# A change to a kernel

A Trainium2 kernel in Tile. Each change is traced through the code before it is run; then its result is given, and at the end why.

## The inputs

From the reference program:

~~~python
D_MODEL = 2048
BATCH = 1
SEQ = 256
DEPTH = 2
CHUNK = 64
PE_DIM = 256
EPS = 1e-6
RNN_WIDTH = 2048
RNN_BLOCKS = 16
RNN_BLOCK = 128
CONV_WIDTH = 4
LRU_C = 8.0
ATT_HEADS = 16
HEAD_DIM = 128
KV_HEADS = 4
ATT_WIDTH = 2048
KV_WIDTH = 512
IDX_HEADS = 16
IDX_DIM = 64
TOPK_MAX = 256
Q_BLOCK = 128
N_BUCKETS = 32
MAX_DISTANCE = 128
SG_CHUNK = 128
SG_GROUPS = 16
SG_GROUP = 128
SG_WIDTH = 2048
EVEN_SPLITS = (RNN_WIDTH, RNN_WIDTH, ATT_WIDTH, KV_WIDTH, KV_WIDTH, ATT_WIDTH, IDX_HEADS * IDX_DIM, IDX_DIM, IDX_HEADS)
EVEN_IN = 2 * RNN_WIDTH + 2 * ATT_WIDTH + 2 * KV_WIDTH + IDX_HEADS * IDX_DIM + IDX_DIM + IDX_HEADS
ODD_IN = 3 * SG_WIDTH
N_EVEN = (DEPTH + 1) // 2
N_ODD = DEPTH // 2
kernel_name = 'hybrid_rglru_dsa_sgu_trunk'
_first_inputs = setup_inputs
~~~

The reference program's inputs, by name, type and shape:

~~~text
x: float32 [1, 256, 2048]
p: float32 [2, 1, 256, 256]
norm_gain: float32 [2, 2048]
rel_bias: float32 [32, 16]
even_w_in: float32 [1, 2048, 10320]
conv_w: float32 [1, 4, 2048]
conv_b: float32 [1, 2048]
lru_w_r: float32 [1, 16, 128, 128]
lru_b_r: float32 [1, 16, 128]
lru_w_i: float32 [1, 16, 128, 128]
lru_b_i: float32 [1, 16, 128]
lru_lambda: float32 [1, 2048]
q_norm: float32 [1, 128]
k_norm: float32 [1, 128]
even_w_out: float32 [1, 4096, 2048]
odd_w_in: float32 [1, 2048, 6144]
sg_ln_g: float32 [1, 2048]
sg_ln_b: float32 [1, 2048]
sg_w_s: float32 [1, 16, 128, 128]
sg_b_s: float32 [1, 16, 128]
odd_w_out: float32 [1, 2048, 2048]
pe_w: float32 [2, 256, 2048]
pe_gate_norm: float32 [2, 2048]
pe_w_gate: float32 [2, 2048, 2048]
~~~

## The kernel

This version passes the check below. Parts that the changes do not touch are left out, as marked.

~~~python
from collections import deque
from contextlib import ExitStack
import concourse.bass as bass
import concourse.tile as tile
from concourse import mybir
from concourse._compat import with_exitstack
import concourse._compat as _compat
def _quiet(msg, *args, **kwargs):
    pass
_compat.warn_once_per_call_stack = _quiet
_compat.log.warn_once_per_call_stack = _quiet
bass.log.warn_once_per_call_stack = _quiet
F32 = mybir.dt.float32
F32R = mybir.dt.float32r
AF = mybir.ActivationFunctionType
OP = mybir.AluOpType
AX = mybir.AxisListType
PSUM = bass.MemoryType.PSUM
DRAM = bass.MemoryType.DRAM
T = 256
D = 2048
KT = 16
PAIRS = 8
H = 16
KV = 4
IH = 16
EPS = 1e-6
IDX_SCALE = (64 ** -0.5) * (16 ** -0.5)
NEG = -1e30
OUT_OF_RANGE = -3.0e38
TAKEN = -3.4e38
TAKEN_ABOVE = -3.39e38
GELU_C = 0.7978845608028654
GELU_A = 0.044715
C_NG = 0
C_PG = 32
C_CW = 64
C_CB = 128
C_BR = 144
C_BI = 160
C_LAM = 176
C_QN = 192
C_KN = 193
C_ALL = 194
N_BUCKET_COLS = 384
PAIRED = ('o',)
HALVES = ('g0', 'y', 'g1')
O_PAIRS = 2
LOADS_AHEAD = 5
AHEAD = 3
class Kept(list):
    pass
class Chunk:
    def __init__(self, ap, cols, mm, half=False):
        self.ap, self.cols, self.mm, self.half = ap, cols, mm, half
        self.prev = self.next = self.raw = self.hl = None
        self.spawn = []
    def follows(self, prev):
        self.prev = prev
        if prev is not None:
            prev.next = self
class Trunk:
    def __init__(self, ctx, tc, a):
        self.tc, self.nc, self.a = tc, tc.nc, a
        pool = lambda name, bufs, **k: ctx.enter_context(tc.tile_pool(name=name, bufs=bufs, **k))
        self.const = pool("const", 1)
        self.small = pool("small", 4)
        self.wraw = pool("wraw", 14)
        self.whl = pool("whl", 5)
        self.buf = pool("buf", 52)
        self.ps = pool("ps", 8, space=PSUM)
        self.dram = pool("dram", 1, space=DRAM)
        self.chunks = []
        self.bg = []
        self.n = 0
        self.done = set()
    def name(self, s):
        self.n += 1
        return f"{s}{self.n}"
    def t(self, shape=(128, 512), dt=F32, name="t"):
        return self.buf.tile(list(shape), dt, tag="b", name=self.name(name))
    def sm(self, shape, name="s"):
        return self.small.tile(shape, F32, tag="s" + "x".join(map(str, shape)), name=self.name(name))
    def kept(self, shape, name="c"):
        return self.const.tile(list(shape), F32, name=self.name(name))
    def pa(self, name="pa"):
        return self.ps.tile([128, 512], F32, tag="a", name=self.name(name))
    def pg(self, name="pg"):
        return self.ps.tile([128, 512], F32, tag="a", name=self.name(name))
    def spawn(self, gen, delay=0):
        self.bg.append([delay, gen])
    def advance(self):
        for e in list(self.bg):
            if e[0] > 0:
                e[0] -= 1
                continue
            try:
                step = next(e[1])
                e[0] = (step or 1) - 1
            except StopIteration:
                self.bg.remove(e)
    def until(self, *keys):
        while not all(k in self.done for k in keys):
            yield
    def wl(self):
        i = self.wnext
        self.wnext += 1
        return [self.a["w"][i, :, o:o + 1024] for o in (0, 1024)]
    def issue_load(self, j):
        c = self.chunks[j]
        if c.prev is None:
            c.raw = self.wraw.tile([128, 1024], F32, tag="raw", name=self.name("raw"))
            self.nc.sync.dma_start(c.raw[:, :c.cols], c.ap)
    def issue_split(self, j):
        nc = self.nc
        c = self.chunks[j]
        raw = c.raw[:, :c.cols]
        hi = self.whl.tile([128, 1024], F32R, tag="hi", name=self.name("hi"))
        lo = self.whl.tile([128, 1024], F32R, tag="lo", name=self.name("lo"))
        nc.scalar.activation(hi[:, :c.cols], raw, AF.Copy)
        self.last_lo = nc.vector.tensor_tensor(lo[:, :c.cols], raw, hi[:, :c.cols].bitcast(F32), op=OP.subtract)
        c.hl = (hi, lo)
        if c.next is not None:
            c.next.raw = c.raw
            nc.gpsimd.dma_start(c.raw, c.next.ap, accum_op=OP.add)
    def feed(self, j, ahead=AHEAD):
        while self.next_split < len(self.chunks) and self.next_split <= j + ahead:
            while self.next_load < len(self.chunks) and self.next_load <= self.next_split + LOADS_AHEAD:
                self.issue_load(self.next_load)
                self.next_load += 1
            self.issue_split(self.next_split)
            self.next_split += 1
    def unit(self, aps, acts, post, n=512, nk=KT, bank=None, order=None):
        st = {}
        bank = bank or self.pg
        order = order or list(range(nk // 2))
        def mm(c):
            def f(hi, lo):
                if c == order[0]:
                    st["ps"] = [bank(), bank()]
                xs = acts()
                for t in range(2):
                    ts = slice(t * 128, (t + 1) * 128)
                    ps = st["ps"][t][:, :n]
                    for k in range(2):
                        kt = c * 2 + k
                        xh, xl = xs[kt // 2]
                        wh, wl = hi[:, k * n:(k + 1) * n], lo[:, k * n:(k + 1) * n]
                        xh, xl = xh[:, kt % 2, ts], xl[:, kt % 2, ts]
                        self.nc.tensor.matmul(ps, xh, wh, start=(c == order[0] and k == 0), stop=False)
                        self.nc.tensor.matmul(ps, xh, wl, start=False, stop=False)
                        self.last_mm = self.nc.tensor.matmul(ps, xl, wh, start=False, stop=(c == order[-1] and k == 1))
                if c == order[-1]:
                    post(st["ps"])
            return f
        return [Chunk(aps[c], 2 * n, mm(c)) for c in order]
    def wunit(self, acts, post, order=None):
        return self.unit(sum((self.wl() for _ in range(4)), []), acts, post, order=order)
    def put(self, *lists):
        for x in lists:
            self.chunks += x
    def spair(self, p, acts, sums, post, order=(0, 1, 2, 3)):
        nc = self.nc
        blk = lambda b, c: self.a["w7"][p, b, c]
        st = {}
        x = lambda par, t: lambda j, i: acts()[j][i][:, par, t * 128:(t + 1) * 128]
        z = lambda n: lambda j, i: sums()[j][i][:, n]
        def first(b):
            if st.get(b) is None:
                st[b] = self.pg(b)
                return True
            return False
        def mm(b, a, c):
            def f(hi, lo):
                new = first(b)
                for k in range(2):
                    j = 2 * c + k
                    wh, wl = hi[:, k * 512:(k + 1) * 512], lo[:, k * 512:(k + 1) * 512]
                    ah, al = a(j, 0), a(j, 1)
                    nc.tensor.matmul(st[b], ah, wh, start=new and k == 0, stop=False, skip_group_check=True)
                    nc.tensor.matmul(st[b], al, wh, start=False, stop=False, skip_group_check=True)
                    self.last_mm = nc.tensor.matmul(st[b], ah, wl, start=False, stop=(c == order[3] and k == 1),
                                                    skip_group_check=True)
                if c == order[3]:
                    after[b].pop(0)()
            return f
        def z_p1():
            st["p1"] = self.t(name="p1")
            nc.scalar.activation(st["p1"], st["Z"], AF.Copy)
        def z_p2():
            st["c11"] = self.t(name="c11")
            nc.scalar.activation(st["c11"], st["Z"], AF.Copy)
        def v_p5():
            st["c22"] = self.t(name="c22")
            nc.vector.tensor_tensor(st["c22"], st["V"], st["p1"], op=OP.add)
        def u_p6():
            st["c12"] = self.t(name="c12")
            nc.vector.tensor_tensor(st["c12"], st["U"], st["p1"], op=OP.add)
        def v_p3():
            nc.vector.scalar_tensor_tensor(st["c12"], st["V"], -1.0, st["c12"], op0=OP.mult, op1=OP.subtract)
        def u_p7():
            nc.vector.scalar_tensor_tensor(st["c22"], st["U"], -1.0, st["c22"], op0=OP.mult, op1=OP.subtract)
            post[1](Kept([st["c12"], st["c22"]]))
        def u_p4():
            nc.vector.tensor_tensor(st["p1"], st["U"], st["p1"], op=OP.add)
            post[0](Kept([st["c11"], st["p1"]]))
        after = {"Z": [z_p1, z_p2], "V": [v_p5, v_p3], "U": [u_p6, u_p7, u_p4]}
        out, chains = [], {}
        for b, w, chain, a in (("Z", 0, 0, x(0, 0)), ("V", 1, 0, z(1)), ("Z", 2, 1, x(1, 0)), ("U", 3, 0, z(2)),
                               ("V", 3, 2, z(3)), ("U", 1, 2, z(0)), ("U", 2, 0, x(1, 1))):
            for i, c in enumerate(order):
                q = Chunk(blk(w, c), 1024, mm(b, a, c), half=i % 2 == 0)
                q.follows(chains.get((chain, c)))
                chains[chain, c] = q
                out.append(q)
        return out
    def half_pair(self, p, acts, sums, st, post):
        nc = self.nc
        x = lambda par, t: lambda j, i: acts()[j][i][:, par, t * 128:(t + 1) * 128]
        z = lambda n: lambda j, i: sums()[j][i][:, n]
        def mm(b, a, c, new, then):
            def f(hi, lo):
                if new and c == 0:
                    st[b] = self.pg(b)
                for k in range(2):
                    wh, wl = hi[:, k * 512:(k + 1) * 512], lo[:, k * 512:(k + 1) * 512]
                    ah, al = a(2 * c + k, 0), a(2 * c + k, 1)
                    nc.tensor.matmul(st[b], ah, wh, start=new and c == 0 and k == 0, stop=False, skip_group_check=True)
                    nc.tensor.matmul(st[b], al, wh, start=False, stop=False, skip_group_check=True)
                    self.last_mm = nc.tensor.matmul(st[b], ah, wl, start=False, stop=(c == 1 and k == 1),
                                                    skip_group_check=True)
                if c == 1:
                    then()
            return f
        def copy(o, b):
            def f():
                st[o] = self.t(name=o)
                nc.scalar.activation(st[o], st[b], AF.Copy)
            return f
        def add(o, b, q):
            def f():
                st[o] = self.t(name=o)
                nc.vector.tensor_tensor(st[o], st[b], st[q], op=OP.add)
            return f
        def neg(o, b):
            nc.vector.scalar_tensor_tensor(st[o], st[b], -1.0, st[o], op0=OP.mult, op1=OP.subtract)
        def p6():
            add("c12", "U", "c22")()
            neg("c12", "p3")
        def done(i, o0, o1):
            hs = st["h%d" % i]
            for h, o in zip(hs, (o0, o1)):
                nc.vector.tensor_tensor(h, h, st[o], op=OP.add)
            post[i](Kept(hs))
        def p7():
            neg("c22", "U")
            done(1, "c12", "c22")
        def p4():
            add("c21", "U", "p1")()
            done(0, "c11", "c21")
        out, chains = [], {}
        for b, w, chain, a, new, then in (
                ("Z", 0, 0, x(0, 0), True, copy("p1", "Z")), ("W", 3, 2, z(3), True, copy("p3", "W")),
                ("V", 1, 0, z(1), True, add("c22", "V", "p1")), ("Z", 2, 1, x(1, 0), False, copy("c11", "Z")),
                ("U", 3, 0, z(2), True, p6), ("U", 1, 2, z(0), False, p7), ("U", 2, 0, x(1, 1), False, p4)):
            for c in range(2):
                q = Chunk(self.a["w7h"][p, w, c], 1024, mm(b, a, c, new, then), half=c == 0)
                q.follows(chains.get((chain, c)))
                chains[chain, c] = q
                out.append(q)
        return out
    def half_stage(self, key, prev, acts, task, *args, before=None, lead=4, tail=3):
        pre = (lambda c: before(c)) if before else (lambda c: [])
        st = {}
        def rest(i):
            def f(ps):
                st["h%d" % i] = []
                for t in range(2):
                    h = self.t(name="h")
                    self.nc.scalar.activation(h, ps[t], AF.Copy)
                    st["h%d" % i].append(h)
            aps = [None] * 4 + self.wl() + self.wl()
            return self.unit(aps, acts, f, order=[4, 5, 6, 7])
        full = lambda c: pre(c) + self.wunit(acts, self.post(task, c, *args))
        cs = full(2) + rest(1) + rest(0) + full(3)
        ss = self.half_pair(HALVES.index(key), acts, lambda: self.ssum[key], st,
                            [self.post(task, c, *args) for c in (0, 1)])
        ss = ss[:10] + pre(1) + [None, None] + ss[10:12] + pre(0) + [None, None] + ss[12:]
        self.put(cs[:lead])
        cs = cs[lead:]
        n = len(ss) - ss.count(None)
        free = len(cs) - tail - ss.count(None)
        due = 0
        for q in ss:
            if q is None:
                self.chunks.append(cs.pop(0))
                continue
            self.chunks.append(q)
            due += free
            while due >= n:
                due -= n
                self.chunks.append(cs.pop(0))
        self.chunks += cs
    def zip(self, cs, pairs, tail=0, extra=((), ())):
        cs, ss = list(cs), []
        for i, p in enumerate(pairs):
            last = i + 1 == len(pairs)
            ss += p[0 if i == 0 else 4:20]
            ss += [None, *extra[0], *p[20:24], *extra[1]] if last and extra[0] else p[20:24]
            ss += ([None] * (2 if extra[1] else 3) if last else pairs[i + 1][:4]) + p[24:]
        n = len(ss) - ss.count(None)
        free = len(cs) - tail - ss.count(None)
        out, due = [], 0
        for q in ss:
            if q is None:
                out.append(cs.pop(0))
                continue
            out.append(q)
            due += free
            if due >= n:
                due -= n
                out.append(cs.pop(0))
        self.chunks += out + cs
    def sums(self, src, g):
        nc = self.nc
        xe = self.t([128, T], name="xe")
        nc.scalar.activation(xe, src[:, 0], AF.Copy, scale=g[0])
        a11, a21 = xe[:, 0:128], xe[:, 128:256]
        a12, a22 = src[:, 1, 0:128], src[:, 1, 128:256]
        s = self.t([128, 4, 128], name="s")
        nc.vector.scalar_tensor_tensor(s[:, 1], a22, g[1], a21, op0=OP.mult, op1=OP.subtract)
        nc.vector.tensor_tensor(s[:, 0], a11, a21, op=OP.subtract)
        nc.vector.scalar_tensor_tensor(s[:, 3], a12, g[1], a11, op0=OP.mult, op1=OP.subtract)
        nc.vector.scalar_tensor_tensor(s[:, 2], s[:, 1], -1.0, a11, op0=OP.mult, op1=OP.subtract)
        nc.vector.tensor_tensor(s[:, 3], s[:, 1], s[:, 3], op=OP.subtract)
        return s
    def split(self, src, gain=None, scale=None):
        nc = self.nc
        hi = self.t(src.shape, F32R, "xh")
        lo = self.t(src.shape, F32R, "xl")
        if gain is not None:
            for s in range(2):
                g = gain[:, s:s + 1]
                nc.scalar.activation(hi[:, s], src[:, s], AF.Copy, scale=g)
                nc.vector.scalar_tensor_tensor(lo[:, s], src[:, s], g, hi[:, s].bitcast(F32),
                                               op0=OP.mult, op1=OP.subtract)
        elif scale is not None:
            nc.scalar.activation(hi, src, AF.Copy, scale=scale)
            nc.vector.scalar_tensor_tensor(lo, src, scale, hi.bitcast(F32), op0=OP.mult, op1=OP.subtract)
        else:
            nc.scalar.activation(hi, src, AF.Copy)
            nc.vector.tensor_tensor(lo, src, hi.bitcast(F32), op=OP.subtract)
        return hi, lo
    def fm(self, a0, a1, name="fm"):
        pt = self.pa(name)
        with self.tc.issue_after(self.last_mm.ins):
            for k in range(2):
                for t, x in ((0, a0), (1, a1)):
                    self.nc.tensor.transpose(pt[:, k * T + t * 128:k * T + (t + 1) * 128],
                                             x[:, k * 128:(k + 1) * 128], self.ident)
        return pt.rearrange("p (a b) -> p a b", a=2)
    def rms(self, ss, key):
        nc = self.nc
        m = self.sm([128, 2])
        nc.vector.tensor_reduce(m, ss, axis=AX.X, op=OP.add)
        nc.vector.tensor_scalar(m, m, 1.0 / D, EPS, op0=OP.mult, op1=OP.add)
        r = self.kept([128, 4], "r" + key)
        nc.gpsimd.tensor_tensor(r[:, 0:2], m, self.mhalf[:, 0:2], op=OP.pow)
        nc.gpsimd.tensor_scalar(r[:, 2:4], r[:, 0:2], 0.5, None, op0=OP.mult)
        self.r[key] = r
        self.done.add("r" + key)
    def rt(self, key, t):
        return self.r[key][:, t:t + 1]
    def rth(self, key, t):
        return self.r[key][:, 2 + t:3 + t]
    def consts(self):
        nc, a = self.nc, self.a
        self.cols = self.kept([128, C_ALL], "cols")
        nc.sync.dma_start(self.cols, a["cols"])
        self.ident = self.kept([128, 128], "ident")
        nc.gpsimd.dma_start(self.ident, a["ident"])
        self.mhalf = self.kept([128, 8], "mhalf")
        nc.gpsimd.memset(self.mhalf, -0.5)
        warm = self.kept([128, 8], "warm")
        nc.scalar.activation(warm, self.mhalf, AF.Tanh)
        self.r = {}
    def bias_table(self):
        nc, a = self.nc, self.a
        rel = self.kept([32, H], "rel")
        nc.gpsimd.dma_start(rel, a["rel_bias"])
        oh = self.kept([32, N_BUCKET_COLS], "oh")
        nc.gpsimd.dma_start(oh, a["onehot"])
        yield 4
        ps = self.pa("bt")
        with self.tc.issue_after(self.last_mm.ins):
            nc.tensor.matmul(ps[:H, :N_BUCKET_COLS], rel, oh, start=True, stop=True)
        sb = self.kept([H, N_BUCKET_COLS], "bt")
        nc.scalar.activation(sb, ps[:H, :N_BUCKET_COLS], AF.Copy)
        bd = self.bias_d = self.dram.tile([H, 128, 512], F32, name="bias_d")
        yield
        nc.scalar.dma_start(bass.AP(tensor=bd.tensor, offset=bd.offset, ap=[[128 * 512, H], [513, 128], [1, 383]]),
                            sb[:, None, :383].to_broadcast([H, 128, 383]))
        self.done.add("bias")
    def lru_params(self):
        nc = self.nc
        lam = self.cols[:, C_LAM:C_LAM + 16]
        sm = lambda: self.kept([128, 16], "lp")
        ab, e, w, w2, acc, den = sm(), sm(), sm(), sm(), sm(), sm()
        self.sp2, self.spm4 = sm(), sm()
        self.hbr, self.hbi = sm(), sm()
        nc.vector.scalar_tensor_tensor(ab, lam, -1.0, lam, op0=OP.mult, op1=OP.max)
        nc.vector.tensor_scalar(self.hbr, self.cols[:, C_BR:C_BR + 16], 0.5, None, op0=OP.mult)
        nc.vector.tensor_scalar(self.hbi, self.cols[:, C_BI:C_BI + 16], 0.5, None, op0=OP.mult)
        nc.scalar.activation(e, ab, AF.Exp, scale=-1.0)
# ... lines 415 to 515 left out
    def evac(self, ps, key, name):
        out = []
        for t in range(2):
            x = ps[t] if isinstance(ps, Kept) else self.t(name=name)
            self.nc.scalar.activation(x, ps[t], AF.Copy, scale=self.rt(key, t))
            out.append(x)
        return out
    def head_sums(self, xs, ss):
        sq = self.t([128, 128], name="sq")
        for t in range(2):
            for h in range(4):
                x = xs[t][:, h * 128:(h + 1) * 128]
                self.nc.vector.scalar_tensor_tensor(sq, x, 1.0, x, op0=OP.mult, op1=OP.mult, accum_out=ss[:, t, h:h + 1])
    def flat(self, x):
        return x.rearrange("p a b -> p (a b)")
# ... lines 531 to 556 left out
    def v_task(self, ps):
        self.v = self.evac(ps, "x", "v")
        self.done.add("v")
        yield
    def q_task(self, g, ps):
        nc = self.nc
        qs = self.evac(ps, "x", "q")
# ... lines 564 to 578 left out
        for p in range(2):
            self.spawn(self.head_pair(g, p, qT[p]), 0)
            yield 5
    def head_pair(self, g, p, qT):
# ... lines 583 to 600 left out
        yield
        parts = ((0, 256, 1), (256, 384, 0))
        mx = self.sm([128, 4])
        sm = self.sm([128, 4])
        for h in range(2):
            l = self.t([128, 384], name="L")
            for i, (c0, c1, t) in enumerate(parts):
                x = 2 * i + h
                nc.vector.scalar_tensor_tensor(l[:, c0:c1], lg[h][:, c0:c1], self.rq[g][:, t, 2 * p + h:2 * p + h + 1],
                                               bm[h][:, c0:c1], op0=OP.mult, op1=OP.add)
                nc.vector.tensor_reduce(mx[:, x:x + 1], l[:, c0:c1], axis=AX.X, op=OP.max, negate=True)
            L.append(l)
            yield
        for h in range(2):
            for i, (c0, c1, t) in enumerate(parts):
                x = 2 * i + h
                nc.scalar.activation(L[h][:, c0:c1], L[h][:, c0:c1], AF.Exp, bias=mx[:, x:x + 1],
# ... lines 618 to 633 left out
        for h in range(2):
# ... lines 635 to 637 left out
            nc.tensor.matmul(po[:, o1:o1 + 128], PT[h][:, 256:384], self.v[1][:, kv], start=False, stop=True)
        yield from self.until(f"gb{g}")
        y = self.t(name="yb")
        for h in range(2):
# ... lines 642 to 647 left out
        yield
        self.yb[2 * g + p] = self.split(self.fm(y[:, 0:T], y[:, T:2 * T], "ybt"))
        yield
    def gb_task(self, g, ps):
        nc = self.nc
        out = []
        for t in range(2):
            th = self.t(name="gb")
            nc.scalar.activation(th, ps[t], AF.Tanh, scale=self.rth("x", t))
            nc.vector.scalar_tensor_tensor(th, th, 1.0, ps[t], op0=OP.add, op1=OP.mult)
            out.append(th)
        self.sgb[g] = out
        self.done.add(f"gb{g}")
        yield
    def ga_task(self, c, ps):
        nc = self.nc
        xs = self.evac(ps, "x", "ga")
        out = []
        for t in range(2):
            th = self.t(name="th")
            nc.scalar.activation(th, ps[t], AF.Tanh, scale=self.rth("x", t))
            nc.vector.scalar_tensor_tensor(th, th, 1.0, xs[t], op0=OP.add, op1=OP.mult)
            out.append(th)
        yield
# ... lines 672 to 676 left out
    def xa_task(self, c, ps):
        nc = self.nc
        xs = self.evac(ps, "x", "xa")
        yield 2
        st = [None, None]
        for p in range(2):
            o = p * T
            xa = self.fm(xs[0][:, o:o + T], xs[1][:, o:o + T], "xat")
            yield from self.lru_gates(2 * c + p, xa, st, p)
        yield
        for a0, d, ti in st:
            nc.scalar.activation(d, d, AF.Sqrt)
        for a0, d, ti in st:
            nc.gpsimd.tensor_tensor(d, d, ti, op=OP.mult)
        yield 2
        for p, (a0, d, ti) in enumerate(st):
            j = 2 * c + p
            h = self.t([128, 2, T], name="hs")
            for s in range(2):
                nc.vector.tensor_tensor_scan(h[:, s], a0[:, s], d[:, s], 0.0, op0=OP.mult, op1=OP.add)
            yield from self.until(f"ga{j}")
            nc.vector.scalar_tensor_tensor(h, h, 0.5, self.sga.pop(j), op0=OP.mult, op1=OP.mult)
            yield
            self.ya[j] = self.split(h)
    def lru_gates(self, j, xa, st, p):
        nc = self.nc
        col = lambda c: self.cols[:, c:c + 1]
        w = self.t([128, 4, 128], name="lw")
        nc.gpsimd.dma_start(w, self.a["lru_w"][j])
        xc = self.t([128, 2, T], name="xc")
        for s in range(2):
            f = 2 * j + s
            nc.scalar.activation(xc[:, s], xa[:, s], AF.Identity, bias=col(C_CB + f), scale=col(C_CW + 48 + f))
        for s in range(2):
            f = 2 * j + s
            for k in (1, 2, 3):
                nc.vector.scalar_tensor_tensor(xc[:, s, k:], xa[:, s, :T - k], col(C_CW + (3 - k) * 16 + f),
                                               xc[:, s, k:], op0=OP.mult, op1=OP.add)
        wh, wl = self.split(w)
        yield
        xh, xl = self.split(xc)
        yield 2
        th = []
        for gate, b in ((0, self.hbr), (1, self.hbi)):
            pg = self.pa("gate")
            x = self.t([128, 2, T], name="tg")
            for s in range(2):
                g, o = gate * 2 + s, pg[:, s * T:(s + 1) * T]
                nc.tensor.matmul(o, wh[:, g], xh[:, s], start=True, stop=False)
                nc.tensor.matmul(o, wh[:, g], xl[:, s], start=False, stop=False)
                nc.tensor.matmul(o, wl[:, g], xh[:, s], start=False, stop=True)
            for s in range(2):
                f = 2 * j + s
                nc.scalar.activation(x[:, s], pg[:, s * T:(s + 1) * T], AF.Tanh, bias=b[:, f:f + 1], scale=0.5)
            th.append(x)
        yield
        tr, ti = th
        d = self.t([128, 2, T], name="tt")
        a0 = self.t([128, 2, T], name="a0")
        for s in range(2):
            f = 2 * j + s
            nc.scalar.activation(d[:, s], tr[:, s], AF.Tanh, bias=self.sp2[:, f:f + 1], scale=self.sp2[:, f:f + 1])
            nc.scalar.activation(a0[:, s], tr[:, s], AF.Exp, bias=self.spm4[:, f:f + 1], scale=self.spm4[:, f:f + 1])
        nc.vector.scalar_tensor_tensor(ti, ti, 1.0, xc, op0=OP.add, op1=OP.mult)
        yield
        nc.vector.scalar_tensor_tensor(d, a0, 1.0, d, op0=OP.add, op1=OP.mult)
        nc.vector.tensor_scalar(a0, d, -1.0, 1.0, op0=OP.mult, op1=OP.add)
        nc.vector.scalar_tensor_tensor(d, d, 2.0, d, op0=OP.subtract, op1=OP.mult)
        nc.vector.tensor_scalar(d, d, 0.0, -0.25, op0=OP.min, op1=OP.mult)
        st[p] = (a0, d, ti)
    def squares(self, h, key, c, t):
        if key not in self.ss:
            self.ss[key] = self.kept([128, 2, 4], "ss")
            self.nss[key] = 0
        j = self.t(name="junk")
        self.nc.scalar.activation(j, h, AF.Square, accum_out=self.ss[key][:, t, c:c + 1])
    def to_acts(self, hs, c, key, gain_col):
        for p in range(2):
            j = 2 * c + p
            o = p * T
            g = self.cols[:, gain_col + 2 * j:gain_col + 2 * j + 2]
            pt = self.fm(hs[0][:, o:o + T], hs[1][:, o:o + T], "ht")
            self.hs.setdefault(key, {})[j] = self.split(pt, g)
            if key in PAIRED or key in HALVES and j < 4:
                self.spawn(self.sums_task(key, j, self.sums(pt, (g[:, 0:1], g[:, 1:2]))))
        for t in range(2):
            self.squares(hs[t], key, c, t)
        self.nss[key] += 1
        if self.nss[key] == 4:
            self.rms(self.ss[key], key)
    def sums_task(self, key, j, s):
        self.ssum.setdefault(key, {})[j] = self.split(s)
        yield
    def load_x(self, c, name="xr"):
        xs = []
        for t in range(2):
            x = self.t(name=name)
            self.nc.sync.dma_start(x, self.a["x"][t * 128:(t + 1) * 128, c * 512:(c + 1) * 512])
            xs.append(x)
        return xs
    def add_x_task(self, c, ps):
        xs = self.load_x(c)
        yield
        for t in range(2):
            self.nc.vector.tensor_tensor(xs[t], ps[t], xs[t], op=OP.add)
        self.h[c] = xs
    def park(self, c):
        hs = self.h.pop(c)
        for t in range(2):
            self.hd[c, t] = self.dram.tile([128, 512], F32, name=self.name("hd"))
            self.nc.sync.dma_start(self.hd[c, t], hs[t])
    def fetch(self, c):
        self.h[c] = []
        for t in range(2):
            h = self.t(name="hr")
            self.nc.sync.dma_start(h, self.hd[c, t])
            self.h[c].append(h)
    def add_h_task(self, c, layer, ps):
        if layer == 1:
            self.fetch(c)
            yield
        hs = self.h[c]
        for t in range(2):
            self.nc.vector.tensor_tensor(hs[t], ps[t], hs[t], op=OP.add)
        yield
        if layer == 1 and "g1" in PAIRED:
            self.park(c)
        self.to_acts(hs, c, f"g{layer}", C_PG + 16 * layer)
        yield
    def gate_task(self, c, layer, ps):
        nc = self.nc
        yield from self.until(f"rg{layer}")
        key = f"g{layer}"
        e = self.e.pop((layer, c))
        if layer == 1 and "g1" in PAIRED:
            self.fetch(c)
            yield
        hs = self.h[c]
        last = layer == 1 and c == 3
        step = 256 if last else 512
        for t in range(2):
            z = self.t(name="z")
# ... lines 819 to 830 left out
    def load_p(self, layer):
        p = self.t([128, 2, T], name="p")
        self.nc.gpsimd.dma_start(p, self.a["pT"][layer])
        yield 2
        self.pT[layer] = {0: self.split(p)}
    def gelu2(self, xs):
        nc = self.nc
        ys = []
# ... lines 839 to 848 left out
    def ov_task(self, c, ps):
# ... lines 850 to 855 left out
        for t in range(2):
            nc.vector.bn_stats(self.st[t][:, c], vs[t])
            self.ov[c, t] = vs[t]
        yield
        if len(self.ov) == 8:
            yield from self.ln()
    def load_ln(self, c):
        self.lnp[c] = []
        for src in ("ln_g", "ln_b"):
            x = self.t(name=src)
            ap = self.a[src]
            self.nc.gpsimd.dma_start(x, bass.AP(tensor=ap.tensor, offset=ap.offset + c * 512, ap=[[0, 128], [1, 512]]))
            self.lnp[c].append(x)
    def ln(self):
# ... lines 870 to 881 left out
        for i, c in enumerate((2, 3, 0, 1)):
# ... lines 883 to 886 left out
            for t in range(2):
                v = self.ov[c, t]
                nc.vector.scalar_tensor_tensor(v, v, mv[t][:, 0:1], g, op0=OP.subtract, op1=OP.mult)
                nc.vector.scalar_tensor_tensor(v, v, sc[t][:, 1:2], b, op0=OP.mult, op1=OP.add)
# ... lines 891 to 906 left out
    def ou_task(self, c, ps):
        us = self.evac(ps, "o", "u")
        yield from self.gelu2(us)
        self.u[c] = us
        self.done.add(f"u{c}")
    def mix_task(self, c):
# ... lines 913 to 915 left out
        for t in range(2):
            pm = self.pa("mix")
            for i in range(4):
                s = slice(i * 128, (i + 1) * 128)
                nc.tensor.matmul(pm[:, s], self.ws[c][:, i], self.ov[c, t][:, s], start=True, stop=True)
            u = self.u[c][t]
            for i in range(4):
# ... lines 923 to 927 left out
    def og_task(self, c, ps):
# ... lines 929 to 931 left out
        for t in range(2):
            y = self.t(name="og")
            nc.scalar.activation(y, ps[t], AF.Tanh, scale=self.rth("o", t))
            nc.vector.scalar_tensor_tensor(y, y, 1.0, ps[t], op0=OP.add, op1=OP.mult)
# ... lines 936 to 938 left out
        for p in range(2):
            o = p * T
            yt = self.fm(ys[0][:, o:o + T], ys[1][:, o:o + T], "yt")
            self.y[2 * c + p] = self.split(yt, scale=0.25)
            if "y" in PAIRED or "y" in HALVES and 2 * c + p < 4:
                self.spawn(self.sums_task("y", 2 * c + p, self.sums(yt, (0.25, 0.25))))
        yield
    def post(self, task, *args, delay=0):
        return lambda ps: self.spawn(task(*args, ps), delay)
    def come(self, key):
        return ([4, 5, 6, 7, 2, 3, 0, 1], (2, 3, 1, 0)) if key in PAIRED else (list(range(8)), (0, 1, 2, 3))
    def stage(self, key, prev, p, acts, task, *args, before=None, lead=5, tail=0):
        if key in HALVES:
            return self.half_stage(key, prev, acts, task, *args, before=before)
        pre = (lambda c: before(c)) if before else (lambda c: [])
        order, by4 = self.come(prev)
        if key not in PAIRED:
            for c in range(4):
                self.put(pre(c), self.wunit(acts, self.post(task, c, *args), order=order))
            return
        plain = sum((pre(c) + self.wunit(acts, self.post(task, c, *args), order=order) for c in (2, 3)), [])
        pair = self.spair(p, acts, lambda: self.ssum[key], [self.post(task, c, *args) for c in (0, 1)], order=by4)
        self.put(plain[:lead])
        self.zip(plain[lead:], [pair], tail, (pre(1), pre(0)))
    def gate_layer(self, layer, p, **kw):
        e = lambda c: self.unit([self.a["pe_w"][layer, c]], lambda: self.pT[layer],
                                lambda ps: self.e.__setitem__((layer, c), ps), nk=2, bank=self.pa)
        self.stage(f"g{layer}", "y" if layer else "", p, lambda: self.hs[f"g{layer}"], self.gate_task, layer, before=e, **kw)
    def program(self):
        nc, a = self.nc, self.a
        self.wnext = 0
        self.next_load = self.next_split = 0
        self.rq, self.sgb, self.yb, self.sga, self.ya, self.ss = {}, {}, {}, {}, {}, {}
        self.h, self.hs, self.pT, self.e, self.ov, self.u, self.y = {}, {}, {}, {}, {}, {}, {}
        self.nss = {}
        self.st, self.lnp = None, {}
        self.xs, self.ssum, self.hd = {}, {}, {}
        xs = lambda: self.xs
        for i in range(3):
            self.put(self.unit([a["idx_w"][i, :, o * 736:(o + 1) * 736] for o in range(8)], xs,
                               self.post(self.idx_task, i), n=368))
        wu = lambda acts, task, *args, **kw: self.put(self.wunit(acts, self.post(task, *args), **kw))
        wu(xs, self.k_task)
        wu(xs, self.v_task)
        for g in range(4):
            wu(xs, self.q_task, g)
            wu(xs, self.gb_task, g)
        for c in range(4):
            wu(xs, self.xa_task, c)
            wu(xs, self.ga_task, c)
        for c in range(4):
            wu(lambda: self.yb, self.add_x_task, c)
        for c in range(4):
            wu(lambda: self.ya, self.add_h_task, c, 0)
        self.chunks[-8].spawn.append(lambda: self.load_p(0))
        index = {k: i for i, k in enumerate(PAIRED)}
        mark = len(self.chunks)
        self.gate_layer(0, index.get("g0"))
        by2, by4 = self.come("g0")
        self.chunks[mark + 18].spawn.append(self.odd_params)
        hs, so = lambda: self.hs["o"], lambda: self.ssum["o"]
        tasks = (self.ov_task, self.ou_task, self.og_task)
        plain = [self.wunit(hs, self.post(task, c), order=by2)
                 for i, task in enumerate(tasks) for c in range(2 if i < O_PAIRS else 0, 4)]
        pairs = [self.spair(len(PAIRED) + i - 1 if i else index["o"], hs, so, [self.post(task, 0), self.post(task, 1)],
                            order=by4) for i, task in enumerate(tasks[:O_PAIRS])]
        for c in range(4):
            plain[2][0].spawn.append(lambda c=c: self.mix_task(c))
        plain = sum(plain, [])
        self.put(plain[:4])
        self.zip(plain[4:], pairs, tail=3 if O_PAIRS == 3 else 10)
        n = len(self.chunks)
        self.stage("y", "o" if O_PAIRS == 3 else "", index.get("y"), lambda: self.y, self.add_h_task, 1)
        self.chunks[n + 8].spawn.append(lambda: self.load_p(1))
        self.gate_layer(1, index.get("g1"), tail=3)
        x = []
        def load_xt(j):
            t = self.t([128, 2, T], name="x")
            nc.sync.dma_start(t, a["xT"][:, 2 * j:2 * j + 2])
            x.append(t)
        with self.tc.manual_schedule():
# ... lines 1020 to 1022 left out
            self.issue_load(1)
            load_xt(1)
            self.issue_load(2)
            for j in range(2, PAIRS):
                load_xt(j)
            self.next_load = 3
            for j in range(PAIRS):
                g = self.cols[:, C_NG + 2 * j:C_NG + 2 * j + 2]
                if j in (0, 1, 3):
                    self.feed(-1, {0: 1, 1: 2, 3: 3}[j])
                self.xs[j] = self.split(x[j], g)
        def x_norm():
            for c in range(4):
                for t, v in enumerate(self.load_x(c, "xn")):
                    if t == 0:
                        self.squares(v, "x", c, t)
                    else:
                        nc.vector.scalar_tensor_tensor(v, v, 1.0, v, op0=OP.mult, op1=OP.mult,
                                                       accum_out=self.ss["x"][:, t, c:c + 1])
                yield
            self.rms(self.ss["x"], "x")
        self.spawn(x_norm(), 8)
        self.spawn(self.bias_table(), 8)
        for j in range(len(self.chunks)):
            if j == 96:
                with self.tc.issue_after(self.last_lo.ins):
                    self.lru_params()
            c = self.chunks[j]
            for mk in c.spawn:
                self.spawn(mk())
            self.feed(j)
            c.mm(*c.hl)
            if not c.half:
                self.advance()
        while self.bg:
            self.advance()
@with_exitstack
def trunk(ctx, tc, a):
    Trunk(ctx, tc, a).program()
def _buckets():
    import numpy as np
    large = ((8, 8), (12, 9), (16, 10), (23, 11), (32, 12), (46, 13), (64, 14), (91, 15))
    oh = np.zeros((32, N_BUCKET_COLS), np.float32)
    for m in range(N_BUCKET_COLS):
        rel = m - 255
        n = abs(rel)
        b = n if n < 8 else [v for lo, v in large if n >= lo][-1]
        oh[b + (16 if rel > 0 else 0), m] = 1.0
    return oh
def _layout(i):
    import numpy as np
    c = lambda v: np.ascontiguousarray(np.asarray(v))
    def tm(w):
        n = w.shape[1] // 512
        return w.reshape(4, 4, 128, n, 512).transpose(3, 0, 2, 1, 4).reshape(n * 4, 128, 2048)
    colsf = lambda v: np.asarray(v).reshape(-1, 128).T
    we = np.asarray(i["even_w_in"])[0]
    wo = np.asarray(i["even_w_out"])[0]
    od = np.asarray(i["odd_w_in"])[0]
    oo = np.asarray(i["odd_w_out"])[0]
    wg = np.asarray(i["pe_w_gate"])
    o = np.cumsum([0, 2048, 2048, 2048, 512, 512, 2048, 1024, 64, 16])
    xa, ga, q, k, v, gb, iq, ik, iw = (we[:, o[n]:o[n + 1]] for n in range(9))
    parts = [tm(k), tm(v)]
    for b in range(4):
        s = slice(512 * b, 512 * (b + 1))
        parts += [tm(q[:, s]), tm(gb[:, s])]
    for b in range(4):
        s = slice(512 * b, 512 * (b + 1))
        parts += [tm(xa[:, s]), tm(ga[:, s])]
    ov, ou, og = od[:, 2048:4096], od[:, :2048], od[:, 4096:]
    seven = lambda w: w[:, :1024].reshape(4, 2, 2, 128, 2, 512).transpose(2, 4, 0, 3, 1, 5).reshape(4, 4, 128, 1024)
    tm2 = lambda w: w.reshape(2, 4, 128, 512).transpose(0, 2, 1, 3).reshape(2, 128, 2048)
    def plain(key, w):
        if key in HALVES:
            return np.concatenate([tm(w[:, 1024:1536]), tm2(w[1024:, 512:1024]), tm2(w[1024:, :512]), tm(w[:, 1536:])])
        return tm(w[:, 1024:] if key in PAIRED else w)
    parts += [tm(wo[2048:]), tm(wo[:2048]), plain("g0", wg[0]), plain("o", ov), plain("o", ou), tm(og[:, 1024:] if O_PAIRS == 3 else og),
              plain("y", oo), plain("g1", wg[1])]
    whole = {"g0": wg[0], "o": ov, "y": oo, "g1": wg[1]}
    half = lambda w: w[:1024, :1024].reshape(2, 2, 2, 128, 2, 512).transpose(2, 4, 0, 3, 1, 5).reshape(4, 2, 128, 1024)
    w7h = np.stack([half(whole[k]) for k in HALVES])
    w7 = np.stack([seven(whole[k]) for k in PAIRED] + [seven(w) for w in (ou, og)[:O_PAIRS - 1]])
    idx = np.concatenate([ik, iw, iq], axis=1).reshape(KT, 128, 3, 368).transpose(2, 1, 0, 3).reshape(3, 128, KT * 368)
    pe = np.asarray(i["pe_w"]).reshape(2, 2, 128, 4, 512).transpose(0, 3, 2, 1, 4).reshape(2, 4, 128, 1024)
    cols = np.concatenate([colsf(i["norm_gain"]), colsf(i["pe_gate_norm"]), colsf(np.asarray(i["conv_w"])[0]),
                           colsf(i["conv_b"]), colsf(i["lru_b_r"]), colsf(i["lru_b_i"]), colsf(i["lru_lambda"]),
                           colsf(i["q_norm"]), colsf(i["k_norm"])], axis=1)
    lw = np.stack([np.asarray(i["lru_w_r"])[0], np.asarray(i["lru_w_i"])[0]]).reshape(2, PAIRS, 2, 128, 128)
    lw = lw.transpose(1, 3, 0, 2, 4).reshape(PAIRS, 128, 4, 128)
    wsT = np.asarray(i["sg_w_s"])[0].reshape(4, 4, 128, 128).transpose(0, 3, 1, 2)
    return {
        "w": np.concatenate(parts, axis=0),
        "w7": c(w7),
        "w7h": c(w7h),
        "idx_w": c(idx),
        "pe_w": c(pe),
        "cols": c(cols),
        "lru_w": c(lw),
        "wsT": c(wsT),
        "b_s": c(np.asarray(i["sg_b_s"])[0].T),
        "ln_g": c(np.asarray(i["sg_ln_g"])[0]),
        "ln_b": c(np.asarray(i["sg_ln_b"])[0]),
        "rel_bias": c(i["rel_bias"]),
        "x": c(np.asarray(i["x"])[0]),
        "xT": c(np.asarray(i["x"])[0].reshape(T, KT, 128).transpose(2, 1, 0)),
        "pT": c(np.asarray(i["p"])[:, 0].reshape(2, T, 2, 128).transpose(0, 3, 2, 1)),
        "ident": np.eye(128, dtype=np.float32),
        "onehot": _buckets(),
    }
def kernel(**inputs):
    import numpy as np
    import concourse.bacc as bacc
    from concourse.bass_utils import run_bass_kernel_spmd
    nc = bacc.Bacc("TRN2", target_bir_lowering=False, num_devices=1)
    arrays = _layout(inputs)
    a = {k: nc.dram_tensor("in_" + k, list(v.shape), F32, kind="ExternalInput").ap() for k, v in arrays.items()}
    a["out"] = nc.dram_tensor("out", [T, D], F32, kind="ExternalOutput").ap()
    with tile.TileContext(nc) as tc:
        trunk(tc, a)
    r = run_bass_kernel_spmd(nc, [{"in_" + k: v for k, v in arrays.items()}], core_ids=[0])
    return np.asarray(r.results[0]["out"]).reshape(1, T, D)
~~~

## The check

Each version is built for the chip and then run in the instruction-level simulator with its race detector on. The run must end, and the outputs must be finite and agree with the reference within bounds. A version can fail by a data race, a semaphore race, a deadlock, NaN or inf, wrong values, a read of memory that it has not written, or a refusal by the build. The simulator fills memory that was never written with NaN and refuses most reads of bytes that still belong to an earlier tile. Tile gives a tile its slot at its first write; tiles of one tag take their slots in the order in which the code first writes them, while other ready work may be reordered; a deadlock over slots is found when the kernel is built.

## Change 1, to the kernel above

~~~diff
--- before.py
+++ after.py
@@ -44,10 +44,10 @@
 C_ALL = 194
 N_BUCKET_COLS = 384
 PAIRED = ('o',)
-HALVES = ('g0', 'y', 'g1')
+HALVES = ('ya',)
 O_PAIRS = 2
 LOADS_AHEAD = 5
-AHEAD = 3
+AHEAD = 2
 class Kept(list):
     pass
 class Chunk:
@@ -66,8 +66,8 @@
         self.const = pool("const", 1)
         self.small = pool("small", 4)
         self.wraw = pool("wraw", 14)
-        self.whl = pool("whl", 5)
-        self.buf = pool("buf", 52)
+        self.whl = pool("whl", 4)
+        self.buf = pool("buf", 56)
         self.ps = pool("ps", 8, space=PSUM)
         self.dram = pool("dram", 1, space=DRAM)
         self.chunks = []
@@ -698,6 +698,8 @@
             nc.vector.scalar_tensor_tensor(h, h, 0.5, self.sga.pop(j), op0=OP.mult, op1=OP.mult)
             yield
             self.ya[j] = self.split(h)
+            if j < 4:
+                self.spawn(self.sums_task("ya", j, self.sums(h, (1.0, 1.0))))
     def lru_gates(self, j, xa, st, p):
         nc = self.nc
         col = lambda c: self.cols[:, c:c + 1]
@@ -988,8 +990,7 @@
             wu(xs, self.ga_task, c)
         for c in range(4):
             wu(lambda: self.yb, self.add_x_task, c)
-        for c in range(4):
-            wu(lambda: self.ya, self.add_h_task, c, 0)
+        self.stage("ya", "", None, lambda: self.ya, self.add_h_task, 0)
         self.chunks[-8].spawn.append(lambda: self.load_p(0))
         index = {k: i for i, k in enumerate(PAIRED)}
         mark = len(self.chunks)
@@ -1097,9 +1098,9 @@
         if key in HALVES:
             return np.concatenate([tm(w[:, 1024:1536]), tm2(w[1024:, 512:1024]), tm2(w[1024:, :512]), tm(w[:, 1536:])])
         return tm(w[:, 1024:] if key in PAIRED else w)
-    parts += [tm(wo[2048:]), tm(wo[:2048]), plain("g0", wg[0]), plain("o", ov), plain("o", ou), tm(og[:, 1024:] if O_PAIRS == 3 else og),
+    parts += [tm(wo[2048:]), plain("ya", wo[:2048]), plain("g0", wg[0]), plain("o", ov), plain("o", ou), tm(og[:, 1024:] if O_PAIRS == 3 else og),
               plain("y", oo), plain("g1", wg[1])]
-    whole = {"g0": wg[0], "o": ov, "y": oo, "g1": wg[1]}
+    whole = {"ya": wo[:2048], "g0": wg[0], "o": ov, "y": oo, "g1": wg[1]}
     half = lambda w: w[:1024, :1024].reshape(2, 2, 2, 128, 2, 512).transpose(2, 4, 0, 3, 1, 5).reshape(4, 2, 128, 1024)
     w7h = np.stack([half(whole[k]) for k in HALVES])
     w7 = np.stack([seven(whole[k]) for k in PAIRED] + [seven(w) for w in (ou, og)[:O_PAIRS - 1]])
~~~

### Trace

1. Hunks.
   - `HALVES` becomes `('ya',)` and `AHEAD` becomes 2.
   - `whl` goes from 5 to 4 slots for tags `hi` and `lo`. `buf` goes from 52 to 56 slots for tag `b`.
   - `xa_task` now also makes `ssum["ya"][j]` for j < 4.
   - `program` replaces four `wu` calls by `self.stage("ya", "", None, ...)`.
   - `_layout` packs `wo[:2048]` through `plain("ya", ...)` and adds `"ya"` to `whole`, so `w7h` has a leading dimension of 1.

2. Space. Each `hi` or `lo` slot is 1024 × 4 = 4096 bytes. Dropping one of each frees 8192 bytes per partition. Four more `b` slots of 512 × 4 = 2048 bytes cost 8192. The sum is unchanged, which closes the space question.

3. Are four `whl` slots enough? `feed(-1, {0: 1, 1: 2, 3: 3}[j])` splits chunks 0, 1 and 2 before any matmul, inside `manual_schedule`, so three slots are used. `feed(0)` then stops at `next_split <= 2`. `feed(1)` splits chunk 3, the fourth slot. `feed(2)` splits chunk 4, which needs the slot of chunk 0, whose matmuls were written two chunks earlier. Each later split waits on an older matmul only, so there is no cycle.

4. Do the weight rows line up? `half_stage` evaluates `full(2) + rest(1) + rest(0) + full(3)`. That takes 4, 2, 2 and 4 rows of `w`. `plain` for a HALVES key gives `tm(w[:, 1024:1536])` 4 rows, `tm2(w[1024:, 512:1024])` 2, `tm2(w[1024:, :512])` 2 and `tm(w[:, 1536:])` 4, in the same order. The keys g0, y and g1 now fall to `tm(w)` with 16 rows, and `stage` takes `wunit` four times, 4 rows each. `HALVES.index("ya")` is 0, and `w7h[0, w, c]` exists for w 0..3 and c 0..1. Rows and indices agree.

5. Call forms. `stage` passes `*args = (0,)`, so `self.post(task, c, *args)` makes `add_h_task(c, 0, ps)`. For c = 0, 1, `ps` is a `Kept` pair of SBUF tiles, and `tensor_tensor(hs[t], ps[t], hs[t])` is a legal vector operation on two full-partition SBUF inputs. `gate_layer(1, ..., tail=3)` still matches a named parameter of `stage`. `index.get` gives None for keys where `p` is unused.

6. Are the sums the right numbers? `self.ya[j] = self.split(h)` has no scale, and `sums(h, (1.0, 1.0))` uses factor 1. `h` is `[128, 2, T]`, so `src[:, 0]` and `src[:, 1, 0:128]` have the intended shapes. `half_pair` reads `acts()[j]` and `sums()[j]` for j = 2c+k in 0..3, exactly the guard `j < 4`. Writing a, b, c, d for a11, a12, a21, a22, the slices are s1 = d−c, s0 = a−c, s2 = a−s1 negated twice into −s1−a, and s3 = s1 − (b−a). The subtract form gives the operation `(in0*g) - in1`, so s2 = c−d−a. These are the signs that the `neg` steps expect, as with the 0.25 pair for key y. Values close.

7. Who writes `ssum["ya"]` before the first read? `sums_task` is spawned in `xa_task(0)` and `xa_task(1)`. The first `z(3)` read comes after the 32 chunks of the `yb` stage. `ya[6]` and `ya[7]` likewise precede their chunk. `h` is still live when `sums` reads it, since its slot release follows every reader.

8. Are `h0` and `h1` present when `done` reads them? Here cs has 24 chunks with 4 led, ss has 14 plus 4 None, and free = 20−3−4 = 13. After ss[:10], nine chunks are popped, then two more, so cs index 14 is out. `rest(1)` ends at 11, before `done(1)` at ss index 11. By ss index 13, index 15 is long out, so `done(0)` finds its pair.

9. Trace-time dictionary reads. `add_h_task(3, 0)` starts on the last `ya` chunk and stores `hs["g0"][6]` one advance later. It is needed seven chunks on. `add_h_task(0, 0)` starts before the last 3 chunks, and `hs["g0"][0]` is ready for the first g0 unit. `self.chunks[-8]` spawns `load_p(0)`. Of the last eight chunks only one is half, so seven advances follow, and `pT[0]` needs three. In stage y, `y[6]` is now read after seven advances instead of about nine. The visible part of `og_task` is short, though its middle lines are left out. `odd_params` is spawned 18 chunks before g0 ends.

10. Slots of tag `b`, the tightest place. During `ga` c=2 the live tiles are `xs` 16, `yb` 16, `ya` 8 and `ssum` 8 = 48. `xa_task(2)` adds 2 evacuated tiles and `xc`, `wh`, `wl`, `xh`, `xl` = 55, then the first `tg` makes 56. The second gate's matmuls are the last readers of wh, wl, xh and xl, so four slots come back before the second `tg`. That fits.

11. For p=1, is there overflow? Before d and a0: 48, plus `st[0]` 3, `xc` 1, `tg` 2 and about 2 for `sga` = 56. `d` then needs a 57th slot. What can release one? `xs[0]` is last read by chunk 0 of `ga` c=3. Those matmuls need `whl`, raw slots and two PSUM banks, none of which depends on a blocked `b` tile. Between the gate banks and those banks no other `a` tile is first written, since the rest of `lru_gates` uses no PSUM. Held banks are xa3's two plus ga3's two, out of 8. So ready matmuls can proceed, release pairs of `xs`, and let `d` and `a0` in. This stalls but does not cycle, with the hidden lines of `ga_task` as the uncertainty.

12. Later peaks. The `yb` stage holds `yb` 16, `ya` 16, `ssum` 8 and h up to 8 = 48. The `ya` stage starts at 32 and adds up to 16 for `hs["g0"]` and about ten temporaries, while the sums leave. The o stage needs no more than before, with four more slots. Key g0 no longer needs sums.

13. PSUM in the `ya` stage. Banks Z, W, V and U plus two for a unit make six, leaving two for `fm`. W is released at `p3`. Accumulation opens each bank with one `start`, and the group owns it alone. Raw chains hold four tiles beside the six or so ahead, of 14. The accumulating DMA rewrites `c.raw` after both split readers, which Tile orders by semaphore.

14. Weighing. No certain fault was found. The riskiest change is the eight `ssum["ya"]` tiles held against only four new slots. It is closed by `xs[0]` being released at ga c=3 chunk 0 without needing a `b` slot. A slot deadlock is the main alternative. The forecast is a pass.

Verdict before the run: it passes the check (chance of passing: 73 in 100).

### Result

The version deadlocked.

~~~text
DeadlockException: Deadlock detected!
Tile ga957_4422 (needed by I-4423, InstActivation from kernel.py::520) is waiting for a slot of tag 'b' of pool 'buf' (bufs=56); all of that tag's slots are held by a0942_4350, ga956_4420, tt941_4349, xc948_4385, xh21_117, xh26_129, xh28_135, xh33_147, xh35_153, xh361_1659, xh37_159, xh390_1802, xh39_165, xh41_171, xh462_2122, xh491_2265, xh563_2585, xh592_2728, xh674_3086, xh703_3229, xh795_3685, xh807_3725, xh811_3737, xh821_3779, xh895_4155, xh907_4195, xh911_4207, xh921_4249, xh949_4394, xh954_4416, xl22_118, xl27_130, xl29_136, xl34_148, xl362_1660, xl36_154, xl38_160, xl391_1803, xl40_16 [cut]
Tile hi1016_4701 (needed by I-4703, InstActivation from kernel.py::120) is waiting for a slot of tag 'hi' of pool 'whl' (bufs=4); all of that tag's slots are held by hi1001_4639, hi1008_4663, hi989_4587, hi993_4609.
Tile raw1071_4969 (needed by I-4970, InstDMACopy from kernel.py::113) is waiting for a slot of tag 'raw' of pool 'wraw' (bufs=14); all of that tag's slots are held by raw1000_4637, raw1007_4661, raw1015_4699, raw1020_4721, raw1023_4739, raw1030_4777, raw1035_4802, raw1043_4844, raw1052_4876, raw1058_4901, raw1065_4939, raw985_4567, raw988_4585, raw992_4607.
If the tiles on a line above must be live at the same time, raise bufs= for their tag or give some of them another tag.
  line 1142, in kernel: with tile.TileContext(nc) as tc:
~~~

## Trying a fix

Step 11 looked at the right phase, but missed the order of first writes. `ga957` is `ga_task(2)`'s second evacuation. The 26 `xh` names visible in the cut list are 8 of `xs`, 8 of `yb`, 4 of `ya`, 4 of `ssum` and two splits of `lru_gates`. With their `xl` partners they make 52, and `a0942`, `tt941`, `xc948` and `ga956` make 56. The gates' `tg` tiles come after `ga957`, so the splits stay. Counting names puts `hi989` at chunk 0 of `ga` c=3. Its banks follow those that `ga_task(2)` likely opens in left-out lines after `th`, so `xs[0]` never leaves. The early `ssum["ya"]` added these eight tiles. A repair must keep them out until `xs` is gone. Rebuilding h as hi + lo during the `yb` stage does this without more space.

~~~diff
--- before.py
+++ after.py
@@ -699,6 +699,10 @@
             yield
             self.ya[j] = self.split(h)
-            if j < 4:
-                self.spawn(self.sums_task("ya", j, self.sums(h, (1.0, 1.0))))
+    def ya_sums(self):
+        for j in range(4):
+            hi, lo = self.ya[j]
+            h = self.t([128, 2, T], name="hy")
+            self.nc.vector.tensor_tensor(h, hi.bitcast(F32), lo.bitcast(F32), op=OP.add)
+            yield from self.sums_task("ya", j, self.sums(h, (1.0, 1.0)))
     def lru_gates(self, j, xa, st, p):
         nc = self.nc
@@ -991,4 +995,5 @@
         for c in range(4):
             wu(lambda: self.yb, self.add_x_task, c)
+        self.chunks[-16].spawn.append(self.ya_sums)
         self.stage("ya", "", None, lambda: self.ya, self.add_h_task, 0)
         self.chunks[-8].spawn.append(lambda: self.load_p(0))
~~~

At `ga957` eight slots are free, more slack than the passing kernel had. The sums start at the third `yb` unit and end 16 chunks before the `ya` stage. There `yb` 16, `ya` 16, sums 8, h 6 and a few temporaries stay near 50 of 56. Rebuilding h loses at most the rounding of lo. The hidden risk is the `ya` stage, at about 50 slots plus short-lived tiles, or PSUM order there, which the first deadlock would have masked. A pass is likelier. Chance of passing: 80 in 100.

The patched version passed the check.

The run confirms that the slot cycle is gone and that the `ya` stage fits; it does not prove the PSUM link, a guess at left-out lines, and the patched version was not run on a chip. The patch cures the fault, keeping the stage at the price of four adds. "must keep them out" is too strong: holding back four would restore the original's four free slots. "end 16 chunks before" is wrong: they start there. "The gates' `tg` tiles come after `ga957`, so the splits stay" gives the wrong reason: the last readers of the splits are the gate matmuls, which write PSUM banks and not `tg`. That they had not run fits the same guess, that their banks come after one that `ga_task(2)` opens.

## Why change 1 failed

A tile keeps its slot until its last reader has run, and tiles of one tag are first written in the order of the code, as the check states. Before the change, 40 long-lived tiles of `xs`, `yb` and `ya` plus the eight in flight, `ga956` among them, left four of 52 slots for the rest of `ga_task(2)`. The change added eight tiles and four slots, so its second evacuated tile had none. The deadlock also needs that `xs` cannot leave first. The message shows `hi989`, the weights of chunk 0 of `ga` c=3, still held; that its matmuls wait for PSUM banks behind `ga_task(2)` is inferred from left-out lines.

On a chip. The build stops while the instructions are being ordered, so no program exists and nothing reaches a chip.

The trace in hindsight. Step 11 went wrong. It found the overflow, then closed it with "no other `a` tile is first written, since the rest of `lru_gates` uses no PSUM". That looked at `lru_gates` alone. `ga_task(2)` runs beside it, and its evacuated tiles and `th` need `b` slots while `xs` is still held for c = 3. The printed `self.sga.pop(j)` multiplies `h` of shape `[128, 2, T]`, so the ga results are likely transposed through `fm`, which takes a tag `a` bank.

Step 11 also counted two `tg` and about two `sga` tiles, but not the evacuated pair, and so put the block at `d`, too late in the order. Its three tiles for `st[0]` were one too many: `tensor_tensor(d, d, ti, op=OP.mult)` on p = 0 needs no new slot and can run early, which frees `ti`.

Step 14 repeated the false closure. The eight added tiles against four added slots deserved more weight. Step 10 counts the first half, p = 0, which ends before `ga_task(2)` starts and did fit; its 56 full slots were a warning for p = 1.

In step 6 "negated twice into −s1−a" is muddled; the code gives `s2 = -s1 - a11` directly.

To carry over. When a change keeps tiles alive from an earlier task, count the slots with every task then in flight, and follow the way out through the in-order first writes of the other tags, PSUM banks included. Derived tiles that are needed only much later can be made later, from operands that are held anyway, once the crowded phase is over.
